# A change to a kernel

A Trainium2 kernel in raw Bass. Each change is traced through the code before it is run; then its result is given, and at the end why.

## The inputs

From the reference program:

~~~python
D_MODEL = 2048
BATCH = 1
SEQ = 256
DEPTH = 2
HEAD_DIM = 128
N_MIX_HEADS = D_MODEL // HEAD_DIM
A_HEADS = N_MIX_HEADS // 4
B_HEADS = (N_MIX_HEADS - A_HEADS) // 2
C_HEADS = N_MIX_HEADS - A_HEADS - B_HEADS
C_KV_HEADS = 2
A_KEY_DIM = 128
A_CHUNK = 16
DILATED_PATTERNS = ((128, 1), (512, 4), (2048, 16))
C_WINDOW = 128
BLOCK = 128
ROPE_THETA = 500000.0
ROPE_DIM = HEAD_DIM // 4
D_FF = 5632
CONV_WIDTH = 3
LN_EPS = 1e-5
ALPHA = (2 * DEPTH) ** 0.25
BETA = (8 * DEPTH) ** -0.25
A_KEY_WIDTH = A_HEADS * A_KEY_DIM
A_WIDTH = A_HEADS * HEAD_DIM
B_WIDTH = B_HEADS * HEAD_DIM
C_WIDTH = C_HEADS * HEAD_DIM
C_KV_WIDTH = C_KV_HEADS * HEAD_DIM
MIX_WIDTH = A_WIDTH + B_WIDTH + C_WIDTH
PROJ_SIZES = (A_KEY_WIDTH, A_KEY_WIDTH, A_WIDTH, A_WIDTH,
              B_WIDTH, B_WIDTH, B_WIDTH,
              C_WIDTH, C_KV_WIDTH, C_KV_WIDTH)
VALUE_BLOCKS = (2, 6, 9)
IN_WIDTH = sum(PROJ_SIZES)
kernel_name = "hybrid_hgrn2_dilated_swa_sink_convffn"
def setup_inputs(seed: int = 0) -> dict:
    key = jax.random.key(seed)
    ks = jax.random.split(key, 24)
    f32 = jnp.float32
    x = jax.random.normal(ks[0], (BATCH, SEQ, D_MODEL), f32)
    blocks = []
    for j, size in enumerate(PROJ_SIZES):
        w = jax.random.normal(ks[1 + j], (DEPTH, D_MODEL, size), f32) * D_MODEL ** -0.5
        if j in VALUE_BLOCKS:
            w = w * BETA
        blocks.append(w)
    w_in = jnp.concatenate(blocks, axis=-1)
    lb_logits = jax.random.normal(ks[11], (DEPTH, A_KEY_WIDTH), f32)
    a_norm_w = 1.0 + 0.02 * jax.random.normal(ks[12], (DEPTH, HEAD_DIM), f32)
    c_sinks = jax.random.normal(ks[13], (DEPTH, C_HEADS), f32)
    w_out = jax.random.normal(ks[14], (DEPTH, MIX_WIDTH, D_MODEL), f32) * (MIX_WIDTH ** -0.5) * BETA
    ln1_g = 1.0 + 0.02 * jax.random.normal(ks[15], (DEPTH, D_MODEL), f32)
    ln1_b = 0.02 * jax.random.normal(ks[16], (DEPTH, D_MODEL), f32)
    w_gate = jax.random.normal(ks[17], (DEPTH, D_MODEL, D_FF), f32) * D_MODEL ** -0.5
    w_up = jax.random.normal(ks[18], (DEPTH, D_MODEL, D_FF), f32) * (D_MODEL ** -0.5) * BETA
    conv_w = jax.random.normal(ks[19], (DEPTH, CONV_WIDTH, D_FF), f32) * CONV_WIDTH ** -0.5
    conv_b = 0.02 * jax.random.normal(ks[20], (DEPTH, D_FF), f32)
    w_down = jax.random.normal(ks[21], (DEPTH, D_FF, D_MODEL), f32) * (D_FF ** -0.5) * BETA
    ln2_g = 1.0 + 0.02 * jax.random.normal(ks[22], (DEPTH, D_MODEL), f32)
    ln2_b = 0.02 * jax.random.normal(ks[23], (DEPTH, D_MODEL), f32)
    return {"x": x, "w_in": w_in, "lb_logits": lb_logits, "a_norm_w": a_norm_w, "c_sinks": c_sinks,
            "w_out": w_out, "ln1_g": ln1_g, "ln1_b": ln1_b, "w_gate": w_gate, "w_up": w_up,
            "conv_w": conv_w, "conv_b": conv_b, "w_down": w_down, "ln2_g": ln2_g, "ln2_b": ln2_b}
def setup_inputs(seed=0):
    import zlib
    import numpy as np
    out = dict(_drawn_inputs(seed))
    spreads = {}
    factors = {'lb_logits': 5.882, 'a_norm_w': 23.48, 'c_sinks': 31.86, 'conv_b': 8.0}
    for name, (base, spread) in spreads.items():
        noise = np.random.default_rng([zlib.crc32(name.encode()), seed]).standard_normal(out[name].shape)
        drawn = base * np.exp(spread * noise) if base else spread * noise
        out[name] = __import__('jax').numpy.asarray(drawn.astype(out[name].dtype))
    for name, factor in factors.items():
        out[name] = (out[name] * factor).astype(out[name].dtype)
    return out
~~~

## The kernel

This version passes the check below. Parts that the changes do not touch are left out, as marked.

~~~python
import itertools
import math
from contextlib import ExitStack
import concourse.bass as bass
import numpy as np
from concourse import mybir
D_MODEL, SEQ, DEPTH, HEAD, D_FF, TAPS = 2048, 256, 2, 128, 5632, 3
A_HEADS, B_HEADS, C_HEADS, C_KV = 4, 6, 6, 2
PATTERNS, C_WINDOW = ((128, 1), (512, 4), (2048, 16)), 128
IN_WIDTH = (4 * A_HEADS + 3 * B_HEADS + C_HEADS + 2 * C_KV) * HEAD
ROPE_THETA, ROPE = 500000.0, HEAD // 4
EPS = 1e-5
ALPHA = (2 * DEPTH) ** 0.25
SCALE = HEAD ** -0.5
NEG = -1e30
P = 128
TT = SEQ // P
KT = D_MODEL // P
FT = D_FF // P
CW = 512
GK = 2
GC = KT // GK
GD = FT // GK
RING = 6
NC_IN, NC_OUT, NC_FF = IN_WIDTH // CW, D_MODEL // CW, D_FF // CW
# ... lines 26 to 32 stand in the diff
X_PIECES = (14, 16, 18, 20)
WARM = 2
AHEAD = 2
NORM_STEPS = 4
HALVED = 2
HW = CW // 2
# ... lines 39 to 41 left out
ORDER = [F_CHUNK, Q_CHUNK] + list(range(4, NC_IN - 2)) + [NC_IN - 1, NC_IN - 2, I_CHUNK, G_CHUNK]
# ... lines 43 to 54 left out
def parts(chunk):
    runs = []
    for name, b0, b1 in (("staged", 0, VB0), ("vB", VB0, QC0), ("staged", QC0, VC0), ("vC", VC0, 4 * NC_IN)):
        lo, hi = max(b0, 4 * chunk), min(b1, 4 * chunk + 4)
# ... lines 59 to 70 left out
MIX_ORDER = [2, 3, 4, 5, 6, 7, 0, 1]
# ... lines 72 to 79 left out
for k, at in enumerate([46, 49, 52, 56, 59, 62, 68, 71, 76, 78, 80, 82]):
# ... lines 81 to 91 left out
for (kind, k), at in sorted(WHEN.items(), key=lambda w: (w[1], KINDS.index(w[0][0]), w[0][1])):
    STEPS.setdefault(at, []).append((kind, k))
POOL_STEPS = {}
for (kind, k), at in sorted(WHEN.items(), key=lambda w: w[1] - 3.1 * (w[0][0] == "level")):
# ... lines 96 to 106 left out
def in_banks(i):
    return (0, 1) if i % 2 == 0 else (2, 3)
# ... lines 109 to 112 left out
def bank_uses():
    uses = [[("xturn", 0)] for _ in range(8)]
    for p in range(BASE_FFN):
# ... lines 116 to 119 left out
        for kind, k in STEPS.get(p, ()):
            banks = {"turn": None, "level": (6, 7) if k == 0 else (6 + k % 2,), "score": (6 + k % 2,),
                     "flip": (4,), "value": (5,), "hout": (6, 7), "mirror": (7,), "hturn": (4, 5)}.get(kind, ())
            if kind == "turn":
                banks = [4 + pair for pair in turned_pairs(ORDER[k])]
            for b in banks:
                uses[b].append((kind, k))
    uses[spare_bank(0)].append(("half", 0))
    for b in range(8):
        uses[b].append(("xturn", 1))
# ... lines 130 to 139 stand in the diff
ACT_LINKS, FFN_LINKS = 8, 8 * NC_FF
LB_AT = GC + 1
PIECES = TT * NC_OUT
AFFINE_AT = GC + 1
# ... lines 144 to 150 stand in the diff
def program(nc, x, x_t, w_in, lb_t, a_norm_w, c_sinks, w_out, ln1_g, ln1_b, w_gate, w_up, par_t,
            w_down, ln2_g, ln2_b, c_ident, c_flip, c_bias, c_level, c_rope, out):
    F32, F32R, U8 = mybir.dt.float32, mybir.dt.float32r, mybir.dt.uint8
    ACT, ALU, AX = mybir.ActivationFunctionType, mybir.AluOpType, mybir.AxisListType
    ctx = ExitStack()
    with ctx:
        def sb(name, shape, dt=F32):
            return ctx.enter_context(nc.sbuf_tensor(name, shape, dt))
        def sem(name):
            return ctx.enter_context(nc.semaphore(name))
        raw_at = (nc.sbuf_base + 31) // 32 * 32
# ... lines 162 to 170 stand in the diff
        fconv = flat[:, 1024:2048].rearrange("p (q m s) -> p q m s", q=2, m=2)
        fsilu = flat[:, 2048:3072].rearrange("p (q m s) -> p q m s", q=2, m=2)
        ident = sb("ident", [P, P])
# ... lines 174 to 180 left out
        stats = sb("stats", [P, TT, NC_OUT + 1, 6])
# ... lines 182 to 191 left out
        hT = nc.alloc_sbuf_tensor_at("hT", [P, FT, 2, SEQ], F32R, offset=arena_base)
        lnb1 = nc.alloc_sbuf_tensor_at("lnb1", [P, 2, D_MODEL], F32,
                                       offset=arena_base + FT * 2 * SEQ * 4 - 2 * D_MODEL * 4)
        place = [arena_base]
        def at(name, shape, dt=F32, size=4):
# ... lines 197 to 226 left out
        ps = ctx.enter_context(nc.psum_tensor("ps", [P, 8, CW], F32))
# ... lines 228 to 230 left out
        psum_free = [sem(f"psum_free{b}") for b in range(8)]
# ... lines 232 to 237 left out
        half_x_in, first_xhi, first_x = sem("half_x_in"), sem("first_xhi"), sem("first_x")
        lb_max, lb_exp = sem("lb_max"), sem("lb_exp")
        xhi_done, x_ready, natural = sem("xhi_done"), sem("x_ready"), sem("natural")
        scaled = sem("scaled")
        aff_half, half_xhi, half_x = sem("aff_half"), sem("half_xhi"), sem("half_x")
        rope_done, f_ready, qk_ready = sem("rope_done"), sem("f_ready"), sem("qk_ready")
        max_done, exp_done, prob_done = sem("max_done"), sem("exp_done"), sem("prob_done")
        ovar_done, ostd_done, gate_done, o_gated = (sem("ovar_done"), sem("ostd_done"), sem("gate_done"),
                                                    sem("o_gated"))
        ln_var, ln_std, ln_done = sem("ln_var"), sem("ln_std"), sem("ln_done")
        half_done, conv_done, silu_done = sem("half_done"), sem("conv_done"), sem("silu_done")
        h_full, h_hi, h_done = sem("h_full"), sem("h_hi"), sem("h_done")
        act_link, dve_link, pool_link, ffn_link = (sem("act_link"), sem("dve_link"), sem("pool_link"),
                                                   sem("ffn_link"))
        taps_done, centred = sem("taps_done"), [sem(f"centred{t}") for t in range(TT)]
# ... lines 253 to 258 stand in the diff
            eng.wait_ge(psum_full[bank], layer * len(FULL[bank]) + (FULL[bank].index(use) + 1))
        def wait_free(pe, layer, bank, use):
            pe.wait_ge(psum_free[bank], layer * len(USES[bank]) + (USES[bank].index(use) + 1))
        def wait_read(eng, layer, bank, use):
            eng.wait_ge(psum_free[bank], layer * len(USES[bank]) + (USES[bank].index(use) + 2))
        def wait_groups(eng, layer, n):
            eng.wait_ge(pe_used, layer * GROUPS + (n + CREDIT))
        def naturals(layer, which):
            return PIECES * (2 * layer + which)
        def carry_wait(eng, n):
            if eng is nc.vector:
                eng.memset(spare[:, n:n + 1], 0.0)
            else:
                eng.tensor_tensor(spare[:, n:n + 1], spare[:, 0:1], spare[:, 0:1], ALU.add)
        class Link:
            def __init__(self, eng, semaphore):
                self.eng, self.sem, self.base, self.n = eng, semaphore, 0, 0
            def __call__(self, ins):
# ... lines 277 to 282 stand in the diff
        @block.sync
        def _(sp):
            def load(w, layer, moving, n, row, col):
                s = (moving + n) % RING
                wait_groups(sp, layer, moving + n + 1 - RING)
                if row == 0:
                    sp.sem_inc(first_rows, 1)
                src = w[bass.ds(layer, 1), row * P:(row + GK) * P, bass.ds(col, CW)]
                sp.dma_start(raw[:, s, :, :], src.rearrange("l (k p) n -> p (l k) n", p=P)).then_inc(raw_in[s], 16)
            for layer in range(DEPTH):
                for i, chunk in enumerate(ORDER[:2]):
                    for j in range(GC):
# ... lines 295 to 300 left out
                        if layer == 0 and i == 0 and AHEAD <= j < RING:
                            sp.wait_ge(raw_in[j - AHEAD], 16)
# ... lines 303 to 309 left out
                for i in range(NC_IN - 4, NC_IN):
                    for j in range(GC):
                        load(w_in, layer, 0, i * GC + j, j * GK, ORDER[i] * CW)
                for c in range(0, NC_OUT):
                    for j in range(GC):
                        load(w_out, layer, c * GC, BASE_OUT + j, MIX_ORDER[j] * GK, c * CW)
                for c in range(0, NC_FF):
# ... lines 317 to 327 stand in the diff
                    if c == POOL_PIECE:
                        sp.wait_ge(pool_fin, t + 1)
                    else:
                        sp.wait_ge(fin_done, POOL_PIECE * t + c + 1)
                    sp.dma_start(rows[t, :, c * CW:(c + 1) * CW], xres[:, t, c * CW:(c + 1) * CW])\
                        .then_inc(out_done, 16)
            sp.wait_ge(out_done, 16 * TT * NC_OUT)
        @block.gpsimd
        def _(pool):
            link = Link(pool, pool_link)
# ... lines 338 to 344 left out
            def row(a, layer):
                return a[layer:layer + 1, :]
            def affine_op(layer, n):
# ... lines 348 to 353 left out
                cols = slice(c * CW, (c + 1) * CW)
# ... lines 355 to 367 left out
            for layer in range(DEPTH):
# ... lines 369 to 371 left out
                for p in range(BASE_FFN):
# ... lines 373 to 386 left out
                    for step, k in POOL_STEPS.get(p, ()):
# ... lines 388 to 407 left out
                        if step == "level" and k >= 1:
# ... lines 409 to 414 left out
                            first, second = (lambda m, a=a: m[:, :, :].rearrange(
# ... lines 416 to 436 left out
                        if step == "evac" and k == G_AT:
                            wait_read(pool, layer, in_banks(k)[1], ("proj", k))
                            pool.wait_ge(small_in, layer * 32 + 32)
                            gain = anorm[:, :].unsqueeze(1).broadcast_to([P, TT * A_HEADS, HEAD])
                            pool.tensor_tensor(heads(gA[:, :, :]), heads(gA[:, :, :]), gain, ALU.mult)\
                                .then_inc(gate_done, 1)
                pool.wait_ge(x_ready, layer * 24 + 16)
                carry_wait(pool, 2)
                pool.dma_start(lnb1[:, 0, :], row(ln1_g, layer).broadcast_to([P, D_MODEL])).then_inc(ln1_in, 16)
                pool.dma_start(lnb1[:, 1, :], row(ln1_b, layer).broadcast_to([P, D_MODEL])).then_inc(ln1_in, 16)
# ... lines 447 to 455 stand in the diff
            for t in range(TT):
                pool.wait_ge(z_done, t + 1)
                link(pool.tensor_tensor(xres[:, t, cols], xres[:, t, cols], lnb2[:, 0, cols], ALU.mult))
                pool.tensor_tensor(xres[:, t, cols], xres[:, t, cols], lnb2[:, 1, cols], ALU.add).then_inc(pool_fin, 1)
        @block.scalar
        def _(act):
            link = Link(act, act_link)
# ... lines 463 to 466 left out
            def split_hi(layer, moving, n):
                s = (moving + n) % RING
                act.wait_ge(raw_in[s], layer * (LAYER_FILLS * 16) + ((moving + n) // RING + 1) * 16)
                wait_groups(act, layer, moving + (n + 1 - RING))
# ... lines 471 to 478 left out
            def x_affine(layer, which, b):
# ... lines 480 to 485 left out
                for kk in range(2):
                    col = PAR_LN[which] + 2 * b + kk
# ... lines 488 to 492 left out
            def norm(layer, which):
                act.activation(spare[:, 9 + LEVELS:10 + LEVELS], spare[:, 0:1], ACT.Sqrt)
                for t in range(TT):
# ... lines 496 to 506 left out
                    if layer * 2 + which == 2 * DEPTH - 1:
                        act.wait_ge(ln_scale, 2 * DEPTH + t)
                        cols = slice(POOL_PIECE * CW, (POOL_PIECE + 1) * CW)
                        act.activation(xres[:, t, cols], xres[:, t, cols], ACT.Identity, scale=lns[:, 2, t:t + 1],
                                       bias=lns[:, 0, t:t + 1]).then_inc(z_done, 1)
            def gain_or_bias(layer, n):
                a, c = divmod(n, POOL_PIECE)
                bank = (GAIN_BANKS, BIAS_BANKS)[a][c]
# ... lines 515 to 522 stand in the diff
                b = 4 * half + 2 * q
                act.activation(fsum[:, q, :, :], ps[:, b:b + 2, SEQ:2 * SEQ], ACT.Copy).then_inc(half_done, 1)
            def silu(layer, c, q):
                act.wait_ge(conv_done, layer * PAIRS + c * 2 + (q + 1))
                act.activation(fsilu[:, q, :, :], fconv[:, q, :, :], ACT.Silu).then_inc(silu_done, 1)
            def hidden_hi(layer, c, q):
# ... lines 529 to 534 stand in the diff
                        x_affine(layer, 1, j)
                    if not first or j >= LAG:
                        split_hi(layer, c * (2 * GC), BASE_FFN + j)
                    if not first:
# ... lines 539 to 548 left out
            for layer in range(DEPTH):
                link.base, link.n = layer * ACT_LINKS, 0
                for p in range(BASE_FFN + PRE):
# ... lines 552 to 564 left out
                    for step, k in STEPS.get(p - LAG, ()):
                        if step == "evac":
                            chunk = ORDER[k]
                            wait_groups(act, layer, GC * (k + 1))
                            for t in range(TT):
                                src = ps[:, in_banks(k)[t], :]
                                if chunk == I_CHUNK:
                                    last = act.activation(iA[:, t, :], src, ACT.Copy)
                                elif chunk == G_CHUNK:
                                    last = act.activation(gA[:, t, :], src, ACT.Silu)
# ... lines 575 to 586 left out
                        if step == "turn":
                            for pair in turned_pairs(ORDER[k]):
# ... lines 589 to 594 left out
                                else:
                                    slot = qk_slot(4 * ORDER[k] + 2 * pair)
# ... lines 597 to 622 left out
                        if step == "hturn":
                            for pair in range(2):
                                wait_full(act, layer, 4 + pair, (step, k))
                                act.activation(mix[:, 2 * pair:2 * pair + 2, :],
                                               ps[:, 4 + pair, :].rearrange("p (b s) -> p b s", b=2), ACT.Copy)\
                                    .then_inc(psum_free[4 + pair], 1)
                        if step == "mixsplit":
                            b = MIX_ORDER[k]
                            wait_groups(act, layer, BASE_OUT - GC + b + 1)
# ... lines 632 to 635 left out
                            act.activation(xT[:, 2 * b:2 * b + 2, 0, :], mix[:, 2 * b:2 * b + 2, :], ACT.Copy)\
                                .then_inc(xhi_done, 1)
                norm(layer, 0)
                ffn_chunk(layer, 0, True)
                for c in range(1, TAIL_CHUNK):
                    ffn_chunk(layer, c, False)
# ... lines 642 to 649 stand in the diff
                        hidden_hi(layer, NC_FF - 1, (n - 4) // 2)
                    if layer == DEPTH - 1 and 0 <= n - GB_AT < 2 * POOL_PIECE:
                        gain_or_bias(layer, n - GB_AT)
# ... lines 653 to 657 left out
            act.dma_start(out.rearrange("b (t p) d -> (b t) p d", p=P)[1, :, POOL_PIECE * CW:],
                          xres[:, 1, POOL_PIECE * CW:]).then_inc(out_done, 16)
        @block.vector
        def _(dve):
            link = Link(dve, dve_link)
            for b in range(8):
                dve.nop().then_inc(psum_free[b], 2)
# ... lines 665 to 711 left out
            def first_tiles(layer, which):
# ... lines 713 to 720 left out
                dve.tensor_tensor(xT[:, 1, 1, :], aff[:, 0, 1, :], xT[:, 1, 0, :].bitcast(F32), ALU.subtract)\
                    .then_inc(x_ready, 1)
            def low_part(layer, n, kt, whole):
                dve.wait_ge(xhi_done, layer * 24 + (n + 1))
                dve.tensor_tensor(xT[:, kt:kt + 2, 1, :], whole, xT[:, kt:kt + 2, 0, :].bitcast(F32),
# ... lines 726 to 744 stand in the diff
                cols, late = slice(c * CW, (c + 1) * CW), banks[0] if last_norm else spare_bank(which)
                early_cols, late_cols = slice(c * CW, c * CW + HW), slice(c * CW + HW, (c + 1) * CW)
                for t in range(TT):
                    records = NC_OUT
                    if t == 0:
# ... lines 750 to 757 stand in the diff
                    else:
                        dve.bn_stats(stats[:, t, c, :], xres[:, t, early_cols])
                        wait_groups(dve, layer, (BASE_FFN, GROUPS)[which])
                        whole = dve.tensor_tensor(xres[:, t, late_cols], xres[:, t, late_cols],
                                                  ps[:, late, HW:CW], ALU.add)
                        if last_norm:
                            link(whole)
                        else:
                            whole.then_inc(psum_free[late], 1)
                            wait_read(dve, layer, late, ("half", which))
# ... lines 768 to 770 left out
                    dve.bn_aggr(mv[:, t, :], stats[:, t, 0:records, :].rearrange("p c s -> p (c s)")).then_inc(ln_var, 1)
# ... lines 772 to 792 left out
            def centre(t, c):
                cols = slice(c * CW, (c + 1) * CW)
                dve.scalar_tensor_tensor(xres[:, t, cols], xres[:, t, cols], mv[:, t, 0:1], ps[:, GAIN_BANKS[c], :],
                                         ALU.subtract, ALU.mult).then_inc(centred[t], 1)
            def finish(t, c):
                cols = slice(c * CW, (c + 1) * CW)
# ... lines 799 to 859 left out
            for layer in range(DEPTH):
                for p in range(BASE_FFN + PRE):
# ... lines 862 to 887 left out
                    for step, k in STEPS.get(p - LAG, ()):
# ... lines 889 to 926 left out
                        if step == "score":
                            i, bank = k % 2, 6 + k % 2
# ... lines 929 to 935 left out
                            for t in range(TT):
                                last = dve.reduce_max(hd[:, i, 0, t:t + 1], prob[:, i, keys[t]], AX.X)
# ... lines 938 to 940 left out
                        if step == "finish":
# ... lines 942 to 945 left out
                            for t in range(TT):
                                last = dve.tensor_scalar(prob[:, i, keys[t]], prob[:, i, keys[t]],
# ... lines 948 to 963 left out
                        if step == "hgate":
                            dve.wait_ge(gate_done, layer + 1)
                            dve.tensor_tensor(osb, osb, gA[:, :, :], ALU.mult).then_inc(o_gated, 1)
# ... lines 967 to 969 left out
                        if step == "yevac":
                            y_chunk(layer, 0, k, out_banks(k))
                last_chunk_and_norm(layer, 0)
# ... lines 973 to 986 stand in the diff
                last_chunk_and_norm(layer, 1)
        @block.tensor
        def _(pe):
# ... lines 990 to 992 left out
            pe.nop().then_inc(pe_used, CREDIT)
            for b in range(8):
                pe.nop().then_inc(psum_full[b], 1)
# ... lines 996 to 1009 left out
            def rows_times_group(layer, n, stationary, kts, bank, t, start, stop, second_tile=None):
                s, toks = n % RING, slice(t * P, (t + 1) * P)
                for kk, kt in enumerate(kts):
                    if kk == 1 and second_tile is not None:
                        pe.wait_ge(x_ready, second_tile)
                    hi, lo = stationary[:, kt, 0, toks], stationary[:, kt, 1, toks]
                    pe.matmul(ps[:, bank, :], hi, whi[:, s, kk, :], start=start and kk == 0, stop=False)
# ... lines 1017 to 1028 stand in the diff
                ready = (((half_hi, 1), (first_xhi, 1), (first_x, 1), (half_lo, 1)),
                         ((hi_done, 1), (xhi_done, 1), (x_ready, 1), (lo_done, 1 + CREDIT)))
                for kk, (w_hi, x_hi, x_lo, w_lo) in enumerate(ready):
                    pe.wait_ge(*w_hi)
                    pe.wait_ge(*x_hi)
                    for t in range(TT):
                        pe.matmul(ps[:, in_banks(0)[t], :], xT[:, kk, 0, t * P:(t + 1) * P], whi[:, 0, kk, :],
# ... lines 1036 to 1059 left out
            def half_group(n, stationary, pair, bank, c0, start, stop):
                s, toks = n % RING, slice(P, 2 * P)
                for kk in range(GK):
                    hi, lo = (stationary[:, GK * pair + kk, part, toks] for part in (0, 1))
# ... lines 1064 to 1119 left out
            def ffn_chunk(layer, c, first):
                for half in range(2):
# ... lines 1122 to 1124 left out
                    for j0 in range(1 if first and half == 0 else 0, GC, together):
                        if j0 == 0 and not first:
                            pe.wait_ge((conv_done, h_full)[half], layer * PAIRS + c * 2)
# ... lines 1128 to 1130 left out
                        for part, j in itertools.product(order, range(j0, j0 + together)):
                            n = c * (2 * GC) + (BASE_FFN + half * GC + j)
                            if part is whi:
                                pe.wait_ge(hi_done, layer * GROUPS + n + 1)
                            else:
                                pe.wait_ge(lo_done, layer * GROUPS + n + 1 + CREDIT)
                            for m, kk in itertools.product(range(4), range(GK)):
                                bank, kt = 4 * half + m, GK * j + kk
                                if first and kt == 0 and part is whi:
                                    wait_read(pe, layer, bank, ("xturn", 1))
# ... lines 1141 to 1146 stand in the diff
                    turn_x(layer, 0, [(b, 0) for b in range(8) if b not in late] + [(b, 0) for b in late] +
                           [(b, 1) for b in range(8)])
                for p in range(BASE_FFN - SKEW):
                    i, j = p // GC, p % GC
                    if p < BASE_OUT:
                        banks, kts = in_banks(i), (GK * j, GK * j + 1)
# ... lines 1153 to 1156 left out
                        if j == 0:
                            for b in banks[:1 if layer > 0 and i == 0 else TT]:
                                wait_free(pe, layer, b, ("proj", i))
                    else:
                        c = i - NC_IN
                        banks, kts = out_banks(c), (GK * MIX_ORDER[j], GK * MIX_ORDER[j] + 1)
# ... lines 1163 to 1174 left out
                    for step, k in STEPS.get(p, ()):
# ... lines 1176 to 1244 left out
                        if step == "value":
# ... lines 1246 to 1251 left out
                            cols = slice(h * HEAD, (h + 1) * HEAD)
# ... lines 1253 to 1262 left out
                        if step == "hout":
# ... lines 1264 to 1266 left out
                            for t in range(TT):
                                wait_free(pe, layer, 6 + t, (step, k))
                                for h in range(A_HEADS):
                                    o, cols = ps[:, 6 + t, h * HEAD:(h + 1) * HEAD], slice(h * HEAD, (h + 1) * HEAD)
# ... lines 1271 to 1275 left out
                        if step == "hturn":
                            pe.wait_ge(o_gated, layer + 1)
                            for pair in range(2):
                                wait_free(pe, layer, 4 + pair, (step, k))
                                for b in range(2):
                                    for t in range(TT):
                                        c0 = (2 * pair + b) * P
                                        ins = pe.transpose(
                                            ps[:, 4 + pair, b * SEQ + t * P:b * SEQ + (t + 1) * P],
                                            osb[:, t, c0:c0 + P], ident[:, :])
                                ins.then_inc(psum_full[4 + pair], 1)
                skewed_end(layer, 0, BASE_FFN - SKEW, xT, MIX_ORDER[-SKEW:], out_banks(NC_OUT - 1))
                late = [out_banks(NC_OUT - 1)[1], spare_bank(0)]
                turn_x(layer, 1, [(b, 0) for b in range(8) if b not in late] + [(b, 0) for b in late] +
                       [(b, 1) for b in range(8)])
# ... lines 1291 to 1308 stand in the diff
    count = sum(((lag >= 0) & (lag % d == 0) & (lag // d <= w // d)).astype(np.float64) for w, d in PATTERNS)
    window = (lag >= 0) & (lag < C_WINDOW)
    log_count = np.where(count > 0, np.log(np.maximum(count, 1)), NEG)
    both = np.stack([log_count, np.where(window, 0.0, NEG)]).astype(np.float32)
    return np.concatenate([both[:, 0:P, 0:P], both[:, P:SEQ, :]], axis=2)
# ... lines 1314 to 1335 left out
def kernel(**inputs):
# ... lines 1337 to 1347 left out
    for name, a in values:
        arrays[f"in_{name}_dram"] = a
        args.append(nc.dram_tensor(f"in_{name}_dram", a.shape, _mybir.dt.from_np(a.dtype), kind="ExternalInput").ap())
    args.append(nc.dram_tensor("out_0_dram", (1, SEQ, D_MODEL), _mybir.dt.float32, kind="ExternalOutput").ap())
# ... lines 1352 to 1354 left out
~~~

## The check

Each version is built for the chip and then run in the instruction-level simulator with its race detector on. The run must end, and the outputs must be finite and agree with the reference within bounds. A version can fail by a data race, a semaphore race, a deadlock, NaN or inf, wrong values, a read of memory that it has not written, or a refusal by the build. The simulator fills memory that was never written with NaN and refuses most reads of bytes that still belong to an earlier tile. The race detector takes semaphore waits and drains, with what follows from them, as order. Queue order serves between TensorE's matmuls and transposes, except in the row-tile case below; on another engine it does not order a compute instruction's write after an earlier compute instruction's read, whatever the distance. It also counts as data races, when nothing orders them, two engines on one PSUM bank and 32-partition quadrant, reads included; two matmuls from different row tiles of one tiling mode into one bank and quadrant; and two Pool instructions in which different Q7 cores both read or both write the same 16 partitions, the cores being counted from each operand's start partition. A wait on an engine's compute instruction covers its earlier compute instructions. Most reads of SBUF or PSUM bytes last written under another tensor's name are refused, padding included.

## Change 1, to the kernel above

~~~diff
--- before.py
+++ after.py
@@ -26,7 +26,24 @@
 BASE_OUT = NC_IN * GC
 BASE_FFN = BASE_OUT + NC_OUT * GC
 BASE_DOWN = BASE_FFN + 2 * NC_FF * GC
-GROUPS = BASE_DOWN + NC_OUT * GD
+SETS_AT = ((11, 16, 21, 26, 30), (37, 42, 47, 52))
+SETS = [(half, i) for half in range(2) for i in range(len(SETS_AT[half]))]
+SET_AFTER = [SETS_AT[half][i] for half, i in SETS]
+SET_LOAD = [-1] + SET_AFTER[:-1]
+HALF_GROUPS = [2 * (GD - len(a)) for a in SETS_AT]
+DOWN = sum(HALF_GROUPS)
+DOWN_ENDS = [HALF_GROUPS[0] // 2, HALF_GROUPS[0], HALF_GROUPS[0] + HALF_GROUPS[1] // 2, DOWN]
+PREPARED = len(SETS_AT[0])
+PRODUCTS = ("A12", "S4", "A11", "S1", "S3", "S2", "A22")
+FACTORS = ("B21", "B22", "B11", "T1", "T3", "T2", "T4")
+SLOT = {"B11": 0, "B12": 1, "T3": 1, "B21": 2, "B22": 3, "T1": 4, "T2": 5, "T4": 6}
+TARGET = (0, 2, 4, 5, 7, 6, 1)
+SUMS = (((4,), (4, 6, 5)), ((4, 6, 7), (4, 6, 7, 5)))
+GROUPS = BASE_DOWN + DOWN
+def down_group(n):
+    c = next(c for c in range(NC_OUT) if n < DOWN_ENDS[c])
+    first = (0, *DOWN_ENDS)[c]
+    return c, n - first, n - first + len(SETS_AT[c // 2])
 LAYER_FILLS = GROUPS // RING
 LAG = 3
 SKEW = 5
@@ -130,10 +147,13 @@
     for c in range(NC_OUT):
         for b in in_banks(c):
             uses[b].append(("down", c))
+    for half in range(2):
+        for b in (4, 5, 6, 7):
+            uses[b].append(("prod", half))
     uses[spare_bank(1)].append(("half", 1))
     return uses
 USES = bank_uses()
-FULL = [[u for u in bank if u[0] not in ("proj", "out", "down", "half")] for bank in USES]
+FULL = [[u for u in bank if u[0] not in ("proj", "out", "down", "half", "prod")] for bank in USES]
 PAR_LN = (2 * KT, 0)
 PAR_CONV = 4 * KT
 PAR_COLS = 4 * KT + (TAPS + 1) * FT
@@ -144,7 +164,7 @@
 TAIL_CHUNK = NC_FF - (2 * D_MODEL * 4) // (4 * 2 * SEQ * 4)
 PAIRS = 2 * NC_FF
 POOL_PIECE = NC_OUT - 1
-GB_AT = (NC_OUT - 1) * GD + 6
+GB_AT = 62
 GAIN_BANKS, BIAS_BANKS = (4, 5, 6), (7, 0, 1)
 ROWS_AT = 128
 MASKS = 16 * 3
@@ -162,9 +182,17 @@
         raw = sb("raw", [P, RING, GK, CW])
         wlo = nc.alloc_sbuf_tensor_at("wlo", [P, RING, GK, CW], F32R, offset=raw_at)
         whi = sb("whi", [P, RING, GK, CW], F32R)
+        xT_at = (nc.sbuf_base + 31) // 32 * 32
         xT = sb("xT", [P, KT, 2, SEQ], F32R)
+        sraw = nc.alloc_sbuf_tensor_at("sraw", [P, 7, CW], F32, offset=xT_at)
+        slo = nc.alloc_sbuf_tensor_at("slo", [P, 7, CW], F32R, offset=xT_at)
+        shi = nc.alloc_sbuf_tensor_at("shi", [P, 7, CW], F32R, offset=xT_at + 7 * CW * 4)
+        hsum = nc.alloc_sbuf_tensor_at("hsum", [P, GK, SEQ], F32, offset=xT_at + 14 * CW * 4)
+        hform = nc.alloc_sbuf_tensor_at("hform", [P, 4, P], F32, offset=xT_at + 15 * CW * 4)
         xres = sb("xres", [P, TT, D_MODEL])
+        mix_at = (nc.sbuf_base + 31) // 32 * 32
         mix = sb("mix", [P, KT, SEQ])
+        forms = nc.alloc_sbuf_tensor_at("forms", [P, 3 * PREPARED + 1, 2, P], F32R, offset=mix_at)
         flat = mix[:, :, :].rearrange("p k s -> p (k s)")
         lnb2 = flat.rearrange("p (a d) -> p a d", a=2)
         fsum = flat[:, 0:1024].rearrange("p (q m s) -> p q m s", q=2, m=2)
@@ -253,6 +281,10 @@
         half_tile = sem("half_tile")
         first_tile, ln_scale, ln_act = sem("first_tile"), sem("ln_scale"), sem("ln_act")
         pool_fin, z_done, gb_ready = sem("pool_fin"), sem("z_done"), sem("gb_ready")
+        set_in, set_sums, set_hi, set_lo, set_used = (sem("set_in"), sem("set_sums"), sem("set_hi"), sem("set_lo"),
+                                                      sem("set_used"))
+        hsum_done, hform_done, hform_hi, hform_lo = (sem("hsum_done"), sem("hform_done"), sem("hform_hi"),
+                                                     sem("hform_lo"))
         fin_done, out_done, first_rows = sem("fin_done"), sem("out_done"), sem("first_rows")
         CREDIT = RING
         def wait_full(eng, layer, bank, use):
@@ -277,6 +309,21 @@
                 self.n += 1
                 ins.then_inc(self.sem, 1)
                 self.eng.wait_ge(self.sem, self.base + self.n)
+        def set_count(layer, k):
+            return layer * len(SETS) + k + 1
+        def pair_count(layer, pair):
+            return layer * PREPARED + pair + 1
+        def third_form(pair):
+            if pair < len(SETS_AT[1]):
+                return hT[:, GK * pair, :, P:SEQ]
+            return forms[:, 3 * PREPARED + pair - len(SETS_AT[1]), :, :]
+        def operand(pair, name):
+            if name == "S3":
+                return third_form(pair)
+            if name in ("S1", "S2", "S4"):
+                return forms[:, 3 * pair + ("S1", "S2", "S4").index(name), :, :]
+            t, kk = int(name[1]) - 1, int(name[2]) - 1
+            return hT[:, GK * pair + kk, :, t * P:(t + 1) * P]
         def x_quarter(c):
             return x[:, :, c * CW:(c + 1) * CW].rearrange("b (t p) d -> p (b t) d", p=P)
         block = ctx.enter_context(nc.Block())
@@ -317,11 +364,21 @@
                     for half, w in enumerate((w_gate, w_up)):
                         for j in range(GC):
                             load(w, layer, c * (2 * GC), BASE_FFN + half * GC + j, j * GK, c * CW)
-                for two in range(0, NC_OUT // 2):
-                    for half in range(2):
-                        col = two * (2 * CW) + half * CW
-                        for j in range(GD):
-                            load(w_down, layer, two * (2 * GD), BASE_DOWN + half * GD + j, j * GK, col)
+                for n in range(DOWN):
+                    c, _, pair = down_group(n)
+                    load(w_down, layer, 0, BASE_DOWN + n, pair * GK, c * CW)
+                    if n - RING in SET_LOAD:
+                        k = SET_LOAD.index(n - RING)
+                        half, pair = SETS[k]
+                        if k == 0:
+                            wait_groups(sp, layer, BASE_DOWN)
+                        if layer + k > 0:
+                            sp.wait_ge(set_used, set_count(layer, k - 1))
+                        for kk in (1, 0):
+                            row = (GK * pair + kk) * P
+                            sp.dma_start(sraw[:, 2 * kk:2 * kk + 2, :].rearrange("p s n -> p (s n)"),
+                                         w_down[layer, row:row + P, half * 2 * CW:(half + 1) * 2 * CW])\
+                                .then_inc(set_in, 16)
             rows = out.rearrange("b (t p) d -> (b t) p d", p=P)
             for t in range(TT):
                 for c in range(NC_OUT - t):
@@ -447,9 +504,9 @@
                 for n in range(2 * PIECES):
                     affine_op(layer, n)
                 pool.wait_ge(h_done, layer * PAIRS + PAIRS)
+                pool.wait_ge(set_used, set_count(layer, len(SETS) - 1))
                 carry_wait(pool, 3)
                 pool.dma_start(lnb2[:, 0, :], row(ln2_g, layer).broadcast_to([P, D_MODEL])).then_inc(ln2_in, 16)
-                wait_groups(pool, layer, BASE_DOWN + GD // 2)
                 pool.dma_start(lnb2[:, 1, :], row(ln2_b, layer).broadcast_to([P, D_MODEL])).then_inc(ln2_in, 16)
                 pool.wait_ge(ln2_in, layer * 32 + 32)
             cols = slice(POOL_PIECE * CW, (POOL_PIECE + 1) * CW)
@@ -515,8 +572,7 @@
                 if n == 0:
                     act.wait_ge(ln2_in, 32 * DEPTH)
                     act.wait_ge(h_full, layer * PAIRS + PAIRS)
-                if bank < 4:
-                    wait_read(act, layer, bank, ("down", 2))
+                wait_read(act, layer, bank, ("down", 2) if bank < 4 else ("prod", 1))
                 act.activation(ps[:, bank, :], lnb2[:, a, c * CW:(c + 1) * CW], ACT.Copy).then_inc(gb_ready, 1)
             def low_sum(layer, c, half, q):
                 wait_groups(act, layer, c * (2 * GC) + (BASE_FFN + (half + 1) * GC))
@@ -529,6 +585,25 @@
                 act.wait_ge(h_full, layer * PAIRS + c * 2 + (q + 1))
                 act.activation(hT[:, bass.ds(c * 4 + 2 * q, 2), 0, :], fconv[:, q, :, :], ACT.Copy)\
                     .then_inc(h_hi, 1)
+            def set_high(layer, k, part):
+                names = (FACTORS[0:2], FACTORS[2:5], FACTORS[5:7])[part]
+                for name in names:
+                    if name[0] == "T":
+                        act.wait_ge(set_sums, 4 * (set_count(layer, k) - 1) + ("T1", "T3", "T2", "T4").index(name) + 1)
+                    elif name == "B21":
+                        act.wait_ge(set_in, 32 * set_count(layer, k))
+                    act.activation(shi[:, SLOT[name], :], sraw[:, SLOT[name], :], ACT.Copy).then_inc(set_hi, 1)
+            def form_high(layer, pair):
+                act.wait_ge(hform_done, 3 * pair_count(layer, pair))
+                act.activation(forms[:, 3 * pair:3 * pair + 3, 0, :], hform[:, 0:3, :], ACT.Copy)
+                act.activation(third_form(pair)[:, 0, :], hform[:, 3, :], ACT.Copy).then_inc(hform_hi, 1)
+            def set_steps(layer, n):
+                for k, a in enumerate(SET_LOAD):
+                    if k < PREPARED and n == max(a + 6, 8):
+                        form_high(layer, k)
+                    part = n - max(a + 6, 8)
+                    if 0 <= part < 3:
+                        set_high(layer, k, part)
             def ffn_chunk(layer, c, first):
                 for j in range(GC):
                     if first:
@@ -642,8 +717,9 @@
                 act.wait_ge(natural, naturals(layer, 1))
                 for c in range(TAIL_CHUNK, NC_FF):
                     ffn_chunk(layer, c, False)
-                for n in range(NC_OUT * GD):
+                for n in range(DOWN):
                     split_hi(layer, 0, BASE_DOWN + n)
+                    set_steps(layer, n)
                     if n in (3, 5):
                         low_sum(layer, NC_FF - 1, 1, (n - 3) // 2)
                     if n in (4, 6):
@@ -726,19 +802,109 @@
                                   ALU.subtract).then_inc(x_ready, 1)
             def y_chunk(layer, which, c, banks):
                 use = ("out", "down")[which]
-                wait_groups(dve, layer, BASE_OUT + GC * (c + 1) if which == 0 else BASE_DOWN + GD * (c + 1))
+                wait_groups(dve, layer, BASE_OUT + GC * (c + 1) if which == 0 else BASE_DOWN + DOWN_ENDS[c])
                 if c == 0 and layer + which == 0:
                     dve.wait_ge(xres_in, 16 * NC_OUT)
                 if c == 0 and layer + which > 0:
                     dve.wait_ge(natural, naturals(layer, which))
                 cols = slice(c * CW, (c + 1) * CW)
+                if which == 1 and c % 2 == 0:
+                    dve.wait_ge(set_used, set_count(layer, (PREPARED, len(SETS))[c // 2] - 1))
                 for t in range(TT):
+                    if which == 1 and c % 2 == 1:
+                        dve.tensor_tensor(xres[:, t, cols], xres[:, t, cols], ps[:, banks[t], :], ALU.add)\
+                            .then_inc(psum_free[banks[t]], 1)
+                        continue
                     dve.scalar_tensor_tensor(xres[:, t, cols], xres[:, t, cols], ALPHA, ps[:, banks[t], :],
                                              ALU.mult, ALU.add).then_inc(psum_free[banks[t]], 1)
+                if which == 1 and c % 2 == 0:
+                    return
                 for t in range(TT):
                     wait_read(dve, layer, banks[t], (use, c))
                     last = dve.bn_stats(stats[:, t, c, :], xres[:, t, cols])
                 link(last)
+            def products(layer, c):
+                cols = slice(c * CW, (c + 1) * CW)
+                if c % 2 == 0:
+                    for t in range(TT):
+                        wait_read(dve, layer, in_banks(c)[t], ("down", c))
+                for i in range(4):
+                    for t in range(TT):
+                        banks = SUMS[t][c % 2]
+                        if i >= len(banks):
+                            continue
+                        if i == 0 and c % 2 == 1:
+                            ins = dve.scalar_tensor_tensor(xres[:, t, cols], xres[:, t, cols], ALPHA,
+                                                           ps[:, banks[i], :], ALU.mult, ALU.add)
+                        else:
+                            ins = dve.tensor_tensor(xres[:, t, cols], xres[:, t, cols], ps[:, banks[i], :], ALU.add)
+                        link(ins)
+                if c % 2 == 1:
+                    for b in (4, 5, 6, 7):
+                        dve.nop().then_inc(psum_free[b], 1)
+                else:
+                    for t in range(TT):
+                        last = dve.bn_stats(stats[:, t, c, :], xres[:, t, cols])
+                    link(last)
+            def form_sums(layer, pair):
+                count = pair_count(layer, pair)
+                k0 = GK * pair
+                if count > 1:
+                    dve.wait_ge(hform_lo, count - 1)
+                dve.tensor_tensor(hsum[:, :, :], hT[:, k0:k0 + GK, 0, :].bitcast(F32),
+                                  hT[:, k0:k0 + GK, 1, :].bitcast(F32), ALU.add).then_inc(hsum_done, 1)
+                dve.wait_ge(hsum_done, count)
+                a11, a21, a12, a22 = hsum[:, 0, 0:P], hsum[:, 0, P:SEQ], hsum[:, 1, 0:P], hsum[:, 1, P:SEQ]
+                dve.tensor_tensor(hform[:, 0, :], a21, a22, ALU.add).then_inc(hform_done, 1)
+                dve.tensor_tensor(hform[:, 3, :], a11, a21, ALU.subtract)
+                dve.wait_ge(hform_done, 3 * count - 2)
+                dve.tensor_tensor(hform[:, 1, :], hform[:, 0, :], a11, ALU.subtract).then_inc(hform_done, 1)
+                dve.wait_ge(hform_done, 3 * count - 1)
+                dve.tensor_tensor(hform[:, 2, :], a12, hform[:, 1, :], ALU.subtract).then_inc(hform_done, 1)
+            def form_low(layer, pair):
+                dve.wait_ge(hform_hi, pair_count(layer, pair))
+                dve.tensor_tensor(forms[:, 3 * pair:3 * pair + 3, 1, :], hform[:, 0:3, :],
+                                  forms[:, 3 * pair:3 * pair + 3, 0, :].bitcast(F32), ALU.subtract)
+                dve.tensor_tensor(third_form(pair)[:, 1, :], hform[:, 3, :], third_form(pair)[:, 0, :].bitcast(F32),
+                                  ALU.subtract).then_inc(hform_lo, 1)
+            def set_sum(layer, k):
+                done = 4 * (set_count(layer, k) - 1)
+                dve.wait_ge(set_in, 32 * set_count(layer, k))
+                slot = lambda name: sraw[:, SLOT[name], :]
+                dve.tensor_tensor(slot("T1"), slot("B12"), slot("B11"), ALU.subtract).then_inc(set_sums, 1)
+                dve.wait_ge(set_sums, done + 1)
+                dve.tensor_tensor(slot("T3"), slot("B22"), slot("B12"), ALU.subtract).then_inc(set_sums, 1)
+                dve.tensor_tensor(slot("T2"), slot("B22"), slot("T1"), ALU.subtract).then_inc(set_sums, 1)
+                dve.wait_ge(set_sums, done + 3)
+                dve.tensor_tensor(slot("T4"), slot("B21"), slot("T2"), ALU.subtract).then_inc(set_sums, 1)
+            def set_low(layer, k, part):
+                for i in ((0, 1), (2, 3, 4), (5, 6))[part]:
+                    name = FACTORS[i]
+                    if i == 0:
+                        dve.wait_ge(set_sums, 4 * set_count(layer, k))
+                    dve.wait_ge(set_hi, 7 * (set_count(layer, k) - 1) + i + 1)
+                    dve.tensor_tensor(slo[:, SLOT[name], :], sraw[:, SLOT[name], :],
+                                      shi[:, SLOT[name], :].bitcast(F32), ALU.subtract).then_inc(set_lo, 1)
+            def set_steps(layer, n):
+                for k, a in enumerate(SET_LOAD):
+                    at = max(a + 6, 8)
+                    if k < PREPARED and n == at - 1:
+                        form_sums(layer, k)
+                    if k < PREPARED and n == at + 1:
+                        form_low(layer, k)
+                    if n == at:
+                        set_sum(layer, k)
+                    if 0 < n - at < 4:
+                        set_low(layer, k, n - at - 1)
+                for half in range(2):
+                    if n == SETS_AT[half][-1] + 3:
+                        y_chunk(layer, 1, 2 * half, in_banks(2 * half))
+                    if n == SETS_AT[half][-1] + 4:
+                        products(layer, 2 * half)
+                    if n == SETS_AT[half][-1] + 5:
+                        products(layer, 2 * half + 1)
+                if n == DOWN_ENDS[1] + LAG:
+                    y_chunk(layer, 1, 1, in_banks(1))
             def last_chunk_and_norm(layer, which):
                 c, banks = NC_OUT - 1, (out_banks, in_banks)[which](NC_OUT - 1)
                 last_norm = layer * 2 + which == 2 * DEPTH - 1
@@ -750,8 +916,12 @@
                         dve.wait_ge(first_tile, layer * 2 + (which + 1))
                     else:
                         dve.wait_ge(half_tile, layer * 2 + (which + 1))
-                    dve.scalar_tensor_tensor(xres[:, t, cols], xres[:, t, cols], ALPHA, ps[:, banks[t], :],
-                                             ALU.mult, ALU.add).then_inc(psum_free[banks[t]], 1)
+                    if which == 0:
+                        dve.scalar_tensor_tensor(xres[:, t, cols], xres[:, t, cols], ALPHA, ps[:, banks[t], :],
+                                                 ALU.mult, ALU.add).then_inc(psum_free[banks[t]], 1)
+                    else:
+                        dve.tensor_tensor(xres[:, t, cols], xres[:, t, cols], ps[:, banks[t], :], ALU.add)\
+                            .then_inc(psum_free[banks[t]], 1)
                     wait_read(dve, layer, banks[t], (("out", "down")[which], c))
                     if t == 0:
                         link(dve.bn_stats(stats[:, t, c, :], xres[:, t, cols]))
@@ -973,14 +1143,13 @@
                 ffn_chunk(layer, 0, True)
                 for c in range(1, NC_FF):
                     ffn_chunk(layer, c, False)
-                for n in range(NC_OUT * GD):
+                for n in range(DOWN):
                     split_lo(layer, 0, BASE_DOWN + n)
                     if n in (3, 5):
                         up(layer, NC_FF - 1, (n - 3) // 2)
                     if n in (5, 7):
                         hidden_lo(layer, NC_FF - 1, (n - 5) // 2)
-                    if n >= GD and n % GD == LAG - 1:
-                        y_chunk(layer, 1, n // GD - 1, in_banks(n // GD - 1))
+                    set_steps(layer, n)
                 if layer + 1 < DEPTH:
                     for n in range(PRE):
                         split_lo(layer + 1, 0, n)
@@ -1017,12 +1186,12 @@
                     pe.matmul(ps[:, bank, :], hi, wlo[:, s, kk, :], start=False, stop=False)
                     ins = pe.matmul(ps[:, bank, :], lo, whi[:, s, kk, :], start=False, stop=stop and kk == GK - 1)
                 return ins
-            def rows_times_chunk(layer, n, stationary, kts, banks, first, last, second_tile=None):
+            def rows_times_chunk(layer, n, stationary, kts, banks, first, last, second_tile=None, held=None):
                 pe.wait_ge(lo_done, layer * GROUPS + (n + 1 + CREDIT))
                 for t in range(TT):
                     if t == 1 and second_tile is not None:
                         wait_free(pe, layer, banks[1], ("proj", 0))
-                    ins = rows_times_group(layer, n, stationary, kts, banks[t], t, first, last,
+                    ins = rows_times_group(layer, n, stationary, kts, banks[t], t, first and banks[t] != held, last,
                                            second_tile if t == 0 else None)
                 ins.then_inc(pe_used, 1)
             def first_group():
@@ -1141,6 +1310,26 @@
                                 ins = (long_product if part is whi else short_product)(n % RING, kk, kt, m, bank)
                             if part is order[1]:
                                 ins.then_inc(pe_used, 1)
+            def set_of_products(layer, k):
+                half, pair = SETS[k]
+                if half == 0:
+                    pe.wait_ge(hform_lo, pair_count(layer, pair))
+                if k == 0:
+                    pe.wait_ge(h_full, layer * PAIRS + PAIRS)
+                for i, (name, factor) in enumerate(zip(PRODUCTS, FACTORS)):
+                    bank, first, last = TARGET[i], pair == 0, pair == len(SETS_AT[half]) - 1
+                    if first and bank == 2:
+                        wait_free(pe, layer, 2, ("down", 2 * half + 1))
+                    if first and bank >= 4:
+                        wait_free(pe, layer, bank, ("prod", half))
+                    pe.wait_ge(set_lo, 7 * (set_count(layer, k) - 1) + i + 1)
+                    a, s = operand(pair, name), SLOT[factor]
+                    hi, lo = a[:, 0, :], a[:, 1, :]
+                    fresh = first and bank >= 2
+                    pe.matmul(ps[:, bank, :], hi, shi[:, s, :], start=fresh, stop=False)
+                    pe.matmul(ps[:, bank, :], hi, slo[:, s, :], start=False, stop=False)
+                    ins = pe.matmul(ps[:, bank, :], lo, shi[:, s, :], start=False, stop=last and bank != 2)
+                ins.then_inc(set_used, 1)
             for layer in range(DEPTH):
                 if layer > 0:
                     late = [in_banks(NC_OUT - 1)[1], spare_bank(1)]
@@ -1291,18 +1480,21 @@
                 ffn_chunk(layer, 0, True)
                 for c in range(1, NC_FF):
                     ffn_chunk(layer, c, False)
-                for n in range(NC_OUT * GD - SKEW):
-                    c, j = n // GD, n % GD
+                for n in range(DOWN - SKEW):
+                    c, j, pair = down_group(n)
                     if n == 0:
                         pe.wait_ge(conv_done, layer * PAIRS + PAIRS)
                         pe.wait_ge(h_done, layer * PAIRS + (PAIRS - 2))
-                    if n in (GD - 2, GD - 1):
-                        pe.wait_ge(h_done, layer * PAIRS + (PAIRS - GD + n + 1))
+                    if c == 0 and pair >= GD - 2:
+                        pe.wait_ge(h_done, layer * PAIRS + (PAIRS - GD + pair + 1))
                     if j == 0:
                         for b in in_banks(c):
-                            wait_free(pe, layer, b, ("down", c))
-                    rows_times_chunk(layer, BASE_DOWN + n, hT, (GK * j, GK * j + 1), in_banks(c), j == 0,
-                                     j == GD - 1)
+                            if b != 2:
+                                wait_free(pe, layer, b, ("down", c))
+                    rows_times_chunk(layer, BASE_DOWN + n, hT, (GK * pair, GK * pair + 1), in_banks(c), j == 0,
+                                     c % 2 == 1 and pair == GD - 1, held=2)
+                    if n in SET_AFTER:
+                        set_of_products(layer, SET_AFTER.index(n))
                 skewed_end(layer, 1, GROUPS - SKEW, hT, range(GD - SKEW, GD), in_banks(NC_OUT - 1))
 def attention_bias():
     lag = np.arange(SEQ)[:, None] - np.arange(SEQ)[None, :]
~~~

### Trace

1. Hunks in order.
 - Constants: a seven-product scheme for 5 + 4 row pairs of `w_down`. `DOWN`, `DOWN_ENDS` and `SET_LOAD` are new, and `GROUPS` is changed.
 - `bank_uses`: a ("prod", half) use on banks 4 to 7. `FULL` skips it. `GB_AT` = 62.
 - Buffers: `sraw`, `slo`, `shi`, `hsum`, `hform` laid over `xT`; `forms` over `mix`.
 - Nine semaphores, and the helpers `set_count`, `pair_count`, `third_form`, `operand`.
 - Sync: 70 down loads, plus set loads into `sraw` counted by `set_in`.
 - Pool: the `lnb2` load waits for the last `set_used`; the wait at half of chunk 0 goes.
 - ACT: `gain_or_bias` waits on ("prod", 1); `set_high`, `form_high` and `set_steps` are added.
 - DVE: `y_chunk` is changed; `products`, `form_sums`, `form_low`, `set_sum`, `set_low` and `set_steps` are added; the last chunk adds without ALPHA.
 - PE: `held` in `rows_times_chunk`, the new `set_of_products`, and a new down loop.

2. Constants. `IN_WIDTH` = 44 * 128, so `NC_IN` = 11, `GC` = 8, `BASE_OUT` = 88, `BASE_FFN` = 120, `BASE_DOWN` = 120 + 176 = 296. `GD` = 22, so `HALF_GROUPS` = [34, 36], `DOWN` = 70 and `DOWN_ENDS` = [17, 34, 52, 70]. `GROUPS` = 366 = 61 * 6, so `LAYER_FILLS` stays whole and ring slots line up across layers. `SET_AFTER` = [11, 16, 21, 26, 30, 37, 42, 47, 52] and `SET_LOAD` = [-1, 11, 16, 21, 26, 30, 37, 42, 47].

3. Do the overlays fit? `xT` holds 16 * 2 * 256 * 4 = 32768 bytes per partition. `sraw` and `shi` take 14336 each, `hsum` and `hform` 2048 each: 32768 exactly. `forms` is 16 * 2 * 128 * 4 = 16384, the size of `mix`. Both fit.

4. Is `xT` still being read when `sraw` or `hsum` is written? Before set 0's DMA, sync has `wait_groups(sp, layer, BASE_DOWN)`, so every gate and up product is over. The first `hsum` write is at DVE n = 7, behind `split_lo`; raw tile 7 is loaded after that sync wait, and ACT's `split_hi` itself waits for BASE_DOWN + 2 groups. The lines of `split_lo` are left out, but its low part must follow ACT's high part. No fault is shown.

5. Does `forms` overwrite live `fsum` or `fconv`? `form_high` for pair 0 is at ACT n = 8 and waits `hform_done` >= 3. Those increments come from DVE n = 7, after `hidden_lo(layer, NC_FF - 1, 1)` on the same iteration, and a wait covers the engine's earlier instructions. Closed.

6. Does the third form destroy a needed part of `hT`? `third_form(pair)` for pairs 0 to 3 writes `hT[:, GK * pair, :, P:SEQ]`, which is A21. `PRODUCTS` names no A21, and ordinary groups in halves 0 and 1 begin at pairs 5 and 4. Pair 4 uses `forms[:, 15]`, so its A21 survives for half 1. Closed.

7. Slots of one set. The DMAs fill slots 0, 1 (B11, B12) and 2, 3 (B21, B22). T1 reads B12; T3 overwrites slot 1 only after `set_sums` >= done + 1. T2 goes to slot 5, and T4 to slot 6 after done + 3. `set_low` waits for all four sums and for `set_hi` of its factor before writing `slo` over `sraw`. The next DMA waits on `set_used`. These orders hold.

8. Set pacing, first trip. Set 0: `max(-1 + 6, 8)` = 8, so `set_sum` is at DVE n = 8 and `set_low` parts 0, 1, 2 at n = 9, 10, 11. PE runs set 0 after group 11. Loads up to 11 need only groups through n = 5. It flows.

9. Middle trip. Set 1: at = 17, low parts at n = 18, 19, 20, PE after group 16. Load 20 needs BASE_DOWN + 15 groups, which are done. Set 0's `set_used` releases the load issued after tile 17. It flows, and sets 2 and 3 have the same spacing (at = 22 and 27, done by n = 25 and 30).

10. Last set of half 0. Set 4 has `SET_LOAD` = 26, so at = 32. DVE runs `set_sum` at n = 32 and, by `if 0 < n - at < 4: set_low(layer, k, n - at - 1)`, low parts 0, 1, 2 at n = 33, 34, 35. PE issues set 4 after group 30. The question is whether anything on DVE between n = 33 and 35 waits for that set.

11. It does. `if n == SETS_AT[half][-1] + 3` gives 30 + 3 = 33 for half 0, and calls `y_chunk(layer, 1, 0, in_banks(0))` after the k loop of the same iteration. With `which == 1` and c = 0 it runs `dve.wait_ge(set_used, set_count(layer, (PREPARED, len(SETS))[c // 2] - 1))`, which is `set_count(0, 4)` = 5 in layer 0.

12. What raises `set_used` to 5? Only `ins.then_inc(set_used, 1)` at the end of `set_of_products(layer, 4)`. Inside it, product i waits `set_lo` >= 7 * 4 + i + 1. By DVE n = 33 only part 0 has been issued, factors 0 and 1, so `set_lo` stands at 28 + 2 = 30. Product 2 (A11 with B11) needs 31. That increment belongs to part 1, at DVE n = 34, behind the wait for `set_used` >= 5 in DVE's own queue.

13. Could another increment free it? `set_lo` is raised only in `set_low`, on DVE, and `set_used` has no other source. Could the engine pass over the wait? The Trainium skill's PSUM page calls the VectorE queue strict FIFO, and the overview says engines synchronize only through semaphores; a blocked wait holds what follows. Could PE have finished set 4 earlier? No: its factors are not made until DVE n = 33 to 35.

14. Does some earlier wait in `y_chunk` matter? `wait_groups(dve, layer, BASE_DOWN + DOWN_ENDS[0])` asks for 17 down groups, which are met, and the `natural` wait concerns the residual written before the down projection. So DVE does reach the `set_used` wait. PE sits in set 4, before group 31; ACT and sync then stop as the ring fills.

15. Half 1 has the same shape. Set 8: at = 47 + 6 = 53, low parts at n = 54, 55, 56, while `y_chunk(layer, 1, 2, ...)` comes at n = 52 + 3 = 55 and needs `set_used` = 9. Part 2 is behind it.

16. Remaining places. `held=2` keeps bank 2 from being restarted by chunk 1's first group, since S4 opened it; `TARGET` banks 4 to 7 wait for ("prod", half). `hform` reuse waits on `hform_lo`. The `lnb2` load waits for the last set, which closes over `forms`. The new operands are SBUF float32/float32r tiles and one PSUM input per VectorE instruction, all allowed. Nothing here is met before step 12.

17. Weighing. One fault is certain on every schedule: in layer 0, DVE at n = 33 waits for set 4's products, which wait for `slo` factors that DVE writes at n = 34 and 35. The paths before it show no race, unwritten read or illegal operand in the printed lines. The forecast is a hang of DVE and PE in layer 0's down projection, with the other engines held behind them.

Verdict before the run: it deadlocks (chance of passing: 3 in 100).

### Result

The version deadlocked.

~~~text
DeadlockException: Deadlock detected!
simulate(): machine quiescent with 49 timeline(s) still parked — deadlock:
  core 0 I-15208: parked on SemWait { wait: SyncWait { sync_type: semaphore, id: 195, ant_name: Some("set_lo"), wait_mode: sem_ge_imm, wait_value: Some(31), wait_reg: None }, receive_overhead_ns: 29 }
  core 0 I-15230:
~~~

## Trying a fix

Steps 11 and 12 found it: the message's `set_lo` 31 is product 2 of set 4, 7 * 4 + 3, whose factor DVE writes at n = 34. The second parked line is cut. Step 15's half 1 shares the offset. `y_chunk` must follow `set_low` part 2.

~~~diff
--- before.py
+++ after.py
@@ -898,9 +898,9 @@
                         set_low(layer, k, n - at - 1)
                 for half in range(2):
-                    if n == SETS_AT[half][-1] + 3:
+                    if n == SETS_AT[half][-1] + 5:
                         y_chunk(layer, 1, 2 * half, in_banks(2 * half))
-                    if n == SETS_AT[half][-1] + 4:
+                    if n == SETS_AT[half][-1] + 6:
                         products(layer, 2 * half)
-                    if n == SETS_AT[half][-1] + 5:
+                    if n == SETS_AT[half][-1] + 7:
                         products(layer, 2 * half + 1)
                 if n == DOWN_ENDS[1] + LAG:
~~~

`y_chunk` moves to n = 35 and 57, after parts ending at 35 and 56. `products` take 36, 37, 58 and 59. At 37 the odd products still apply ALPHA before `y_chunk(layer, 1, 1, ...)`. Split 35 needs only group 29, so PE's group 34, held for bank 0, closes no cycle. Bank 4 is free before ACT's n = 62. A later fault in left-out lines or layer 1 remains the risk. Chance of passing: 82 in 100.

The patched version passed the check.

The run confirms that no wait cycle is left in either half or layer, in the simulator; the patched version was not run on a chip. It cures the fault by reordering the queue and keeps all seven products. In half 0, DVE trip n = 35 is the first at which `y_chunk` can stand, since part 2 of set 4 is queued there. In half 1, n = 57 is one trip later than part 2 at n = 56 requires. At n = 37, code order alone puts the ALPHA multiply before `y_chunk(layer, 1, 1, ...)`. The half 1 shift was not tested alone.

## Why change 1 failed

A queued wait must not precede work that its own release needs; this follows from the code and in-order queues. Before the change `y_chunk` waited at `n % GD == LAG - 1` for groups whose last low part stood three trips earlier in the same queue. A chip would hang as well: the Trainium skill's PSUM page calls the VectorE queue strict FIFO.

The trace in hindsight. Steps 10 to 13 decided it, and they hold. Step 4 rested partly on the left-out lines of `split_lo`, as it said.

The failing run settles the cycle in the first half only. Half 1 (step 15) was not reached there, since the first half stops the program. The overlay questions of steps 3 to 7 are not settled by the deadlock; the patched version leaves those lines as they are, and it passed the check.

To carry over. When a software-pipelined engine gets a wait on a consumer's completion, place it by trip number and check that every piece that the consumer needs from that same engine is queued earlier, the last set of each half included.
